# A change to a kernel

A Trainium2 kernel in raw Bass. Each change is traced through the code before it is run; then its result is given, and at the end why.

## The inputs

From the reference program:

~~~python
D_MODEL = 1024
BATCH = 1
SEQ = 256
DEPTH = 2
CHUNK = 64
Q_BLOCK = 128
N_MIXERS = 2
EPS = 1e-6
A_HEADS = 8
A_LAT = 128
IDX_HEADS = 8
IDX_DIM = 64
TOPK_MAX = 256
A_Q_COLS = A_HEADS * A_LAT
A_IN_COLS = A_Q_COLS + A_LAT + IDX_HEADS * IDX_DIM + IDX_DIM + IDX_HEADS
B_HEADS = D_MODEL // 256
B_DK = D_MODEL // B_HEADS
B_DV = 2 * B_DK
B_IN_COLS = 2 * D_MODEL + 2 * (B_HEADS * B_DV)
ROPE_BASE = 10000.0
D_FF = 2816
CONV_W = 3
N_A = (DEPTH + N_MIXERS - 1) // N_MIXERS
N_B = DEPTH // N_MIXERS
DEPTH_2 = 1
D_INNER = 2 * D_MODEL
SSD_HEAD_DIM = 64
SSD_HEADS = D_INNER // SSD_HEAD_DIM
SSD_GROUPS = 4
SSD_HEADS_PER_GROUP = SSD_HEADS // SSD_GROUPS
SSD_STATE = 128
CONV_WIDTH = 4
CHUNK_2 = 128
XBC_WIDTH = D_INNER + 2 * SSD_GROUPS * SSD_STATE
DT_MIN = 0.001
DT_MAX = 0.1
POOL_WINDOWS = (2, 4, 8, 16)
POOL_GROUPS = len(POOL_WINDOWS)
POOL_WIDTH = D_MODEL
POOL_GROUP_WIDTH = POOL_WIDTH // POOL_GROUPS
N_BRANCHES = 2
D_FF_2 = 4 * D_MODEL
N_MOD = 6
NORM_EPS = 1e-5
def setup_inputs(seed=0):
    out = dict(first_inputs(seed))
    for name, value in second_inputs(seed + 1).items():
        if name != "x":
            out[name + "_2"] = value
    return out
def setup_inputs(seed=0):
    import zlib
    import numpy as np
    out = dict(_drawn_inputs(seed))
    spreads = {}
    factors = {'a_q_g': 8.0,
     'a_k_g': 7.49,
     'b_out_g': 5.631,
     'f_conv_b': 4.674,
     'b_ada_2': 3.62,
     'norm_mix_w_2': 2.911,
     'conv_b_2': 36.677,
     'd_skip_2': 156.948,
     'ssd_norm_w_2': 5.224,
     'norm_mlp_w_2': 3.694}
    for name, (base, spread) in spreads.items():
        noise = np.random.default_rng([zlib.crc32(name.encode()), seed]).standard_normal(out[name].shape)
        drawn = base * np.exp(spread * noise) if base else spread * noise
        out[name] = __import__('jax').numpy.asarray(drawn.astype(out[name].dtype))
    for name, factor in factors.items():
        out[name] = (out[name] * factor).astype(out[name].dtype)
    return out
~~~

## The kernel

This version passes the check below. Parts that the changes do not touch are left out, as marked.

~~~python
from contextlib import ExitStack
import numpy as np
import concourse.bass as bass
from concourse import mybir
F32 = mybir.dt.float32
F32R = mybir.dt.float32r
BF16 = mybir.dt.bfloat16
ALU = mybir.AluOpType
ACT = mybir.ActivationFunctionType
AX = mybir.AxisListType
P = 128
SEQ, DM = 256, 1024
# ... lines 13 to 24 left out
RING = 6
SLAB = 8 * P
# ... lines 27 to 47 left out
COL, PARAMS = {}, 0
# ... lines 49 to 51 left out
_widths = [("ident", P), ("ones", P), ("halves", 2), ("dup", P), ("cos", SEQ), ("sin", SEQ), ("decay", HEADS_B * SEEN),
# ... lines 53 to 71 left out
def build(nc, x, stream, ada, c_rows, params, consts, out):
    ctx = ExitStack()
    with ctx:
# ... lines 75 to 78 left out
        w_raw = sb("w_raw", [P, RING, SLAB])
        w_hi = sb("w_hi", [P, RING, SLAB], F32R)
        w_lo = sb("w_lo", [P, RING, SLAB], F32R)
        sb("between", [P, LINE])
        a_hi, a_lo = sb("a_hi", [P, NT, SEQ], F32R), sb("a_lo", [P, NT, SEQ], F32R)
# ... lines 84 to 103 left out
        ps = ctx.enter_context(nc.psum_tensor("ps", [P, 8, 512], F32))
# ... lines 105 to 114 left out
        def const(name, n, rows=P, at=0):
            return con[0:rows, CC[name] + at:CC[name] + at + n]
        def pcol(name, at=0, rows=P, n=1):
            return par[0:rows, COL[name] + at:COL[name] + at + n]
        ident, ones = const("ident", P), const("ones", P)
        small_in, par_in, tables_in, x_in = (sem(n) for n in ("small_in", "par_in", "tables_in", "x_in"))
        w_landed = [sem(f"w_landed{i}") for i in range(RING)]
        w_hi_ready, w_lo_ready = sem("w_hi_ready"), sem("w_lo_ready")
        w_used = sem("w_used")
# ... lines 124 to 143 left out
        def split_hi(act, s, it=None, ds=0):
            act.wait_ge(w_landed[s % RING], val(16 * (s // RING + 1), it, 16 * ds // RING))
            if s >= RING:
                act.wait_ge(w_used, val(s - RING + 1, it, ds))
            act.activation(w_hi[:, s % RING], w_raw[:, s % RING], ACT.Copy).then_inc(w_hi_ready, 1)
        def split_lo(dve, s, it=None, ds=0):
            dve.wait_ge(w_hi_ready, val(s + 1, it, ds))
            dve.tensor_tensor(w_lo[:, s % RING], w_raw[:, s % RING], w_hi[:, s % RING].bitcast(F32),
                              ALU.subtract).then_inc(w_lo_ready, 1)
        def slab_ready(pe, s, it=None, ds=0):
            pe.wait_ge(w_lo_ready, val(s + 1, it, ds))
# ... lines 155 to 158 left out
        def slab_gemm(pe, s, o, hi, lo, it=None, ds=0, first=True, last=True, each=None):
            slab_ready(pe, s, it, ds)
            for k in range(NT):
# ... lines 162 to 164 left out
                mm = mm3(pe, o, w_hi[:, s % RING, t], w_lo[:, s % RING, t], hi[:, k], lo[:, k],
                         first and k == 0, last and k == NT - 1)
            mm.then_inc(w_used, 1)
        def two_slabs(pe, s, outs, hi, lo, each):
            slab_ready(pe, s + 1)
            for k in range(NT):
                each(k)
                t = slice(k * P, (k + 1) * P)
                for i, o in enumerate(outs):
                    n = (s + i) % RING
                    mm = mm3(pe, o, w_hi[:, n, t], w_lo[:, n, t], hi[:, k], lo[:, k], k == 0, k == NT - 1)
                    if k == NT - 1:
                        mm.then_inc(w_used, 1)
        def both_slab(pe, s, bank, both, it=None, ds=0, first=True, last=True):
            slab_ready(pe, s, it, ds)
            for k in range(NT):
                t = slice(k * P, (k + 1) * P)
                pe.matmul(ps[:, bank, :].rearrange("p (i t) -> p i t", i=2), w_hi[:, s % RING, t], both[:, k], start=first and k == 0, stop=False)
                mm = pe.matmul(ps[:, bank, 0:SEQ], w_lo[:, s % RING, t], both[:, k, 0], start=False, stop=last and k == NT - 1)
            mm.then_inc(w_used, 1)
        def down_slab(pe, s, hi, lo, first, last, it=None, ds=0, tiles=range(NT)):
            slab_ready(pe, s, it, ds)
            for m in tiles:
                t = slice(m * P, (m + 1) * P)
                o = ps[:, m // 2, (m % 2) * SEQ:(m % 2 + 1) * SEQ]
                mm = mm3(pe, o, w_hi[:, s % RING, t], w_lo[:, s % RING, t], hi, lo,
# ... lines 191 to 254 left out
        def row_root(act, r, sums, at, bank, n, eps, it=None):
            act.wait_ge(sums, at)
            act.activation(row_y, ps[:, bank, 0:SEQ], ACT.Abs_reciprocal_sqrt, bias=eps_cols[eps], scale=1.0 / n).then_inc(root_ready, 1)
        def row_inv(dve, step, r, bank, n, eps, o, done, it=None):
# ... lines 259 to 272 left out
        def vec_inv(dve, step, v, eps):
# ... lines 274 to 276 left out
            step(dve.tensor_scalar(diag[:, 0], ident, inv_tok[:, 0:1], None, ALU.mult))
            dve.tensor_scalar(diag[:, 1], ident, inv_tok[:, 1:2], None, ALU.mult).then_inc(diag_ready, 1)
        def act_prep_pair(act, v, j, g):
            for m in (2 * j, 2 * j + 1):
                if g:
                    act.wait_ge(res_ready, NT * v + m + 1)
                    act.activation(a_hi[:, m], res[:, m], ACT.Copy, scale=pcol(g, m)).then_inc(a_hi_ready, 1)
            act.wait_ge(res_ready, NT * v + 2 * j + 2)
            act.activation(sq[:, 2 * j:2 * j + 2], res[:, 2 * j:2 * j + 2], ACT.Square).then_inc(sq_ready, 2)
        def act_prep(act, v, m, g):
            act.wait_ge(res_ready, NT * v + m + 1)
            act.activation(a_hi[:, m], res[:, m], ACT.Copy, scale=pcol(g, m)).then_inc(a_hi_ready, 1)
# ... lines 289 to 292 left out
        def vec_prep(dve, v, m, g):
            dve.wait_ge(a_hi_ready, NT * v + m + 1)
            dve.scalar_tensor_tensor(out=a_lo[:, m], in0=res[:, m], scalar=pcol(g, m), in1=a_hi[:, m].bitcast(F32),
# ... lines 296 to 302 left out
        def out_pe(pe, s0, two, hi, lo, taken, base, each=(None, None)):
            for m in range(NT):
# ... lines 305 to 307 left out
                if two:
                    slab_gemm(pe, s0 + 2 * m, o, hi, lo, last=False, each=None if m else each[0])
                    slab_gemm(pe, s0 + 2 * m + 1, o, hi[:, NT:2 * NT], lo[:, NT:2 * NT], first=False, each=None if m else each[1])
                else:
                    slab_gemm(pe, s0 + m, o, hi, lo, each=None if m else each[0])
        def out_act(act, s0, per, v, g):
            load_root_table(act, v)
            for m in range(NT):
                for s in range(s0 + per * m, s0 + per * (m + 1)):
                    hi_ahead(act, s + 4)
                act_prep(act, v, m, g)
        def out_vec(dve, s0, per, v, g, first_dot):
            for m in range(NT):
                for s in range(s0 + per * m, s0 + per * (m + 1)):
                    lo_ahead(dve, s + 3)
                dot(dve, first_dot + m, mod[:, first_dot + m:first_dot + m + 1])
                dve.wait_ge(w_used, s0 + per * (m + 1))
# ... lines 325 to 390 left out
        def attention_pe(pe):
# ... lines 392 to 397 left out
            for m in range(NT):
                if m in (0, 4):
                    pe.wait_ge(x_in if m == 0 else x_in_2, 16)
                for b in range(NB):
                    mm = pe.transpose(x_part(m)[:, b * P:(b + 1) * P], x_tok[:, b, m * P:(m + 1) * P], ident)
# ... lines 403 to 405 left out
            def operand(k):
                pe.wait_ge(a_ready, k + 1)
            def in_slab(n, each=None):
                slab_gemm(pe, n, ps[:, in_bank(n), 0:SEQ], a_hi, a_lo, each=each)
            def key_sums(n):
# ... lines 411 to 413 left out
                for b in range(NB):
# ... lines 415 to 417 left out
                    elif n == 1:
                        pe.matmul(ps[:, 6, 2 + b:3 + b], key_squares[0:IDX_DIM, 1, t], ones[0:IDX_DIM, 0:1], start=True, stop=True)
                        mm = pe.matmul(ps[:, 6, 32 + 8 * b:40 + 8 * b], kw_f[64:72, t], con[64:72, CC["ident"] + 64:CC["ident"] + 72],
# ... lines 421 to 447 left out
            in_slab(0, operand)
# ... lines 449 to 461 left out
            for b in range(NB):
                mm = pe.transpose(ps[:, 2, b * P:(b + 1) * P], c_f[:, b * P:(b + 1) * P], ident)
# ... lines 464 to 491 left out
            def turn(h):
# ... lines 493 to 495 left out
                for c in range(3):
                    mm = pe.transpose(ps[:, 6, c * P:(c + 1) * P], prob[:, h % 2, c * P:(c + 1) * P], ident)
# ... lines 498 to 532 left out
        def attention_act(act):
# ... lines 534 to 538 left out
            def high(m):
                act.wait_ge(turned, m // 2 + 1)
                act.activation(a_hi[:, m], x_part(m), ACT.Copy, scale=pcol("mix_g0", m)).then_inc(a_hi_ready, 1)
# ... lines 542 to 627 left out
            act.activation(table_probe[:, 2:3], ident[:, 0:1], ACT.Exp).then_inc(act_step, 1)
# ... lines 629 to 650 left out
        def attention_vec(dve, step):
# ... lines 652 to 654 left out
            def lower(m):
                dve.wait_ge(a_hi_ready, m // 2 * 2 + 2)
                dve.scalar_tensor_tensor(out=a_lo[:, m], in0=x_part(m), scalar=pcol("mix_g0", m), in1=a_hi[:, m].bitcast(F32),
# ... lines 658 to 691 left out
            for i in range(4):
                ins = dve.tensor_scalar(diag[:, i], ident, rs_root[:, i:i + 1], inv_tok[:, i % 2:i % 2 + 1], ALU.mult, ALU.mult)
# ... lines 694 to 726 left out
            def q_var(bank, at, heads):
                for b in range(NB):
                    ins = dve.tensor_scalar(rs_var[:, heads * b:heads * (b + 1)], ps[:, bank, at + heads * b:at + heads * (b + 1)],
                                            inv_lat[:, b:b + 1], EPS_A, ALU.mult, ALU.add)
                ins.then_inc(var_ready, 1)
            def q_scales(r, h0, heads):
                rsqrt(dve, step, r, NB * heads, rs_root[:, 0:NB * heads])
                for b in range(NB):
                    ins = dve.tensor_scalar(q_scale[:, b, h0:h0 + heads], rs_root[:, heads * b:heads * (b + 1)], inv_tok[:, b:b + 1],
                                            float(LAT ** -0.5), ALU.mult, ALU.mult)
                step(ins)
            for r in range(TOPK // 8):
                src = score if r == 0 else work
                if r == 6:
                    dve.wait_ge(q_sum, 1)
                    q_var(6, 64, EARLY)
                elif r == 7:
                    q_scales(RS_Q, 0, EARLY)
                for b in range(NB):
                    if r:
                        dve.wait_ge(replaced, NB * r + b - 1)
                    dve.max(best[:, b], src[:, q_part[b]]).then_inc(best_ready, 1)
                for b in range(NB):
                    dve.wait_ge(best_ready, NB * r + b + 1)
                    dve.match_replace(work[:, q_part[b]], best[:, b], src[:, q_part[b]], TAKEN).then_inc(replaced, 1)
                if r in (1, 3, 5):
                    split_lo(dve, 12 + r // 2)
            dve.wait_ge(replaced, NB * TOPK // 8)
            step(dve.tensor_scalar(pick, work, (MASKED + TAKEN) / 2, -1e30, ALU.is_gt, ALU.mult))
            def maxima(h):
                dve.wait_ge(logit_ready, h + 1)
                for b in range(NB):
                    if h >= 2:
                        dve.wait_ge(exp_ready, 2 * h - 2)
                    dve.tensor_tensor_reduce(logit[:, h % 2, q_part[b]], ps[:, 4 + h % 2, q_part[b]], pick[:, q_part[b]], 1.0, -3.4e38,
                                             ALU.add, ALU.max, peak[:, h % 2, b:b + 1]).then_inc(logit_used, 1)
                dve.wait_ge(logit_used, 2 * h + 2)
                dve.scalar_tensor_tensor(out=low[:, h % 2], in0=peak[:, h % 2], scalar=-1.0, in1=q_scale[:, :, h],
                                         op0=ALU.mult, op1=ALU.mult).then_inc(low_ready, 1)
            def shares(h):
                dve.wait_ge(exp_ready, 2 * h + 2)
                step(dve.reciprocal(share[:, h % 2], mass[:, h % 2]))
                step(dve.tensor_scalar(prob[:, h % 2, q_part[0]], prob[:, h % 2, q_part[0]], share[:, h % 2, 0:1], None, ALU.mult))
                dve.tensor_scalar(prob[:, h % 2, q_part[1]], prob[:, h % 2, q_part[1]], share[:, h % 2, 1:2], None, ALU.mult).then_inc(prob_ready, 1)
            def out_lo(h):
                dve.wait_ge(o_hi_ready, h + 1)
                dve.tensor_tensor(b_lo[:, h], ps[:, 7, 0:SEQ], b_hi[:, h].bitcast(F32), ALU.subtract).then_inc(o_lo_ready, 1)
            maxima(0)
            maxima(1)
            shares(0)
            split_lo(dve, S_AOUT + 1)
            shares(1)
            maxima(2)
            dve.wait_ge(q_sum, 2)
            q_var(0, 0, HEADS_A - EARLY)
            out_lo(0)
            split_lo(dve, S_AOUT + 2)
            for h in range(1, HEADS_A):
                if h > 1:
                    out_lo(h - 1)
                if h + 1 < HEADS_A:
                    shares(h + 1)
                if h == 3:
                    q_scales(RS_Q_LATE, EARLY, HEADS_A - EARLY)
                if h + 2 < HEADS_A:
                    maxima(h + 2)
                split_lo(dve, S_AOUT + 2 + h)
            out_lo(HEADS_A - 1)
            split_lo(dve, S_AOUT + 2 + HEADS_A)
            add_down(dve, S_AOUT + NT, 1, "ffn_g0", 0)
        UNROLL = 4
        LATER = (FF_PAIRS - 4) // UNROLL
        LOOP_DOTS_AT = (0, 2)
        LOOP_DOTS = len(LOOP_DOTS_AT)
        assert LOOP_DOTS * LATER == FFN_DOTS
        assert (FF_PAIRS - 2) % UNROLL == 0
        top[0] = 0
        up, conv = area(2, 2, SEQ), area(2, 2, SEQ)
        gate, glu = area(2, SEQ), area(2, SEQ)
        f = {n: sem(f"ffn_{n}") for n in ("up_out", "tap", "conv", "gate", "glu", "hi", "operand")}
        def pair_at(s0, p):
# ... lines 808 to 813 stand in the diff
                    pe.wait_ge(f["up_out"], val(2 * FF_PAIRS * L + 2 * (p - 2) + half + 1, it, 2 * UNROLL))
                slab_gemm(pe, pair_at(s0, p) + half, ps[:, 6 - 2 * (p % 2) + half, 0:SEQ], a_hi, a_lo, it, 3 * UNROLL, each=each)
            def up_pair(p, it=None):
                for half in range(2):
                    up_half(p, half, it)
            def down(p, it=None):
                pe.wait_ge(f["operand"], val(FF_PAIRS * L + p + 1, it, UNROLL))
                down_slab(pe, s0 + down_order(p), b_hi[:, p % 4], b_lo[:, p % 4], p == 0, p == FF_PAIRS - 1, it, 3 * UNROLL)
            if L:
                up_half(0, 0, each=ready(a_ready, NT * v)(pe))
                sum_added(pe, v)
                up_half(0, 1)
                up_half(1, 0)
            else:
                two_slabs(pe, s0, [ps[:, 6 + half, 0:SEQ] for half in range(2)], a_hi, a_lo, ready(a_ready, NT * v)(pe))
                up_half(1, 0)
# ... lines 830 to 835 stand in the diff
                for u in range(UNROLL):
                    up_pair(3 + u, it)
                    down(1 + u, it)
            for p in range(3 + UNROLL * LATER, FF_PAIRS):
                up_pair(p)
                down(p - 2)
            down(FF_PAIRS - 2)
            down(FF_PAIRS - 1)
        def ffn_act(act, L, s0, v, next_gain):
            def prm(p, j, it):
                c = COL[f"ffn{L}"] + 8 * p + j
                return par[:, c:c + 1] if it is None else par[:, bass.ds(it * 8 * UNROLL + c, 1)]
            def tap(p, half, it=None):
                act.wait_ge(f["up_out"], val(2 * FF_PAIRS * L + 2 * p + half + 1, it, 2 * UNROLL))
                if p >= 2:
                    act.wait_ge(f["glu"], val(FF_PAIRS * L + p - 1, it, UNROLL))
                act.activation(conv[:, p % 2, half], up[:, p % 2, half], ACT.Identity, bias=prm(p, 6 + half, it),
                               scale=prm(p, 3 * half + 2, it)).then_inc(f["tap"], 1)
            def silu(p, it=None):
                act.wait_ge(f["conv"], val(2 * FF_PAIRS * L + 2 * p + 1, it, 2 * UNROLL))
                act.activation(gate[:, p % 2], conv[:, p % 2, 0], ACT.Silu).then_inc(f["gate"], 1)
            def hi(p, it=None):
                act.wait_ge(f["glu"], val(FF_PAIRS * L + p + 1, it, UNROLL))
                if p >= 2:
                    act.wait_ge(w_used, val(pair_at(s0, p) - 3, it, 3 * UNROLL))
                act.activation(b_hi[:, p % 4], glu[:, p % 2], ACT.Copy).then_inc(f["hi"], 1)
            def pair(p, it=None):
                s, ds = pair_at(s0, p), 0 if it is None else 3 * UNROLL
                if p != 1:
                    hi_ahead(act, s + 4, it, ds)
                if p < FF_PAIRS - 1:
                    hi_ahead(act, s + 5, it, ds)
                if p == 0:
                    norm_root(act, v, EPS_A)
                    act.activation(table_probe[:, 5 + L:6 + L], ident[:, 0:1], ACT.Silu).then_inc(act_step, 1)
                tap(p, 0, it)
                if p == 0 and L == 0:
                    act.wait_ge(cond_in, 16)
                    act.activation(cond_row, cond_row, ACT.Silu).then_inc(cond_ready, 1)
                if 2 <= p < FF_PAIRS - 1:
                    hi_ahead(act, s + 6, it, ds)
                tap(p, 1, it)
                if p == 0:
                    hi_ahead(act, s + 6)
                silu(p, it)
                hi(p, it)
                if p == FF_PAIRS - 1:
                    for n in range(5, 8):
                        hi_ahead(act, s + n)
            act.wait_ge(par_in_2, 16)
            pair(0)
            pair(1)
            with act.Fori(0, LATER) as it:
                for u in range(UNROLL):
                    pair(2 + u, it)
            for p in range(2 + UNROLL * LATER, FF_PAIRS):
                pair(p)
            if L:
                load_root_table(act, v + 1)
            for j in range(NT // 2):
                act_prep_pair(act, v + 1, j, next_gain)
            if not L:
                load_root_table(act, v + 1)
                hi_ahead(act, s0 + 3 * FF_PAIRS + 3)
        def ffn_vec(dve, step, L, s0, v, next_gain):
            def prm(p, j, it):
                c = COL[f"ffn{L}"] + 8 * p + j
                return par[:, c:c + 1] if it is None else par[:, bass.ds(it * 8 * UNROLL + c, 1)]
            def evict(p, half, s, it, ds):
                dve.wait_ge(w_used, val(s + half + 1, it, ds))
                dve.tensor_tensor(up[:, p % 2, half], ps[:, 6 - 2 * (p % 2) + half, 0:SEQ], inv[:, :], ALU.mult).then_inc(f["up_out"], 1)
            def taps(p, half, it):
                dve.wait_ge(f["tap"], val(2 * FF_PAIRS * L + 2 * p + half + 1, it, 2 * UNROLL))
                t = conv[:, p % 2, half]
                u = up[:, p % 2, half]
                step(dve.scalar_tensor_tensor(out=t[:, 1:SEQ], in0=u[:, 0:SEQ - 1], scalar=prm(p, 3 * half + 1, it),
                                              in1=t[:, 1:SEQ], op0=ALU.mult, op1=ALU.add))
                dve.scalar_tensor_tensor(out=t[:, 2:SEQ], in0=u[:, 0:SEQ - 2], scalar=prm(p, 3 * half, it),
                                         in1=t[:, 2:SEQ], op0=ALU.mult, op1=ALU.add).then_inc(f["conv"], 1)
            def product(p, it=None):
                dve.wait_ge(f["conv"], val(2 * FF_PAIRS * L + 2 * p + 2, it, 2 * UNROLL))
                dve.wait_ge(f["gate"], val(FF_PAIRS * L + p + 1, it, UNROLL))
                dve.tensor_tensor(glu[:, p % 2], gate[:, p % 2], conv[:, p % 2, 1], ALU.mult).then_inc(f["glu"], 1)
            def low(p, it=None):
                dve.wait_ge(f["hi"], val(FF_PAIRS * L + p + 1, it, UNROLL))
                dve.tensor_tensor(b_lo[:, p % 4], glu[:, p % 2], b_hi[:, p % 4].bitcast(F32), ALU.subtract).then_inc(f["operand"], 1)
            def first_pairs():
                if L == 0:
                    add_pairs(dve, v)
                lo_ahead(dve, s0 + 3)
                lo_ahead(dve, s0 + 4)
                norm_inv(dve, step, v, EPS_A)
                dve.wait_ge(inv_ready, v)
                evict(0, 0, s0, None, 0)
                evict(0, 1, s0, None, 0)
                lo_ahead(dve, s0 + 5)
                taps(0, 0, None)
                taps(0, 1, None)
                evict(1, 0, s0 + 2, None, 0)
                evict(1, 1, s0 + 2, None, 0)
                product(0)
                lo_ahead(dve, s0 + 6)
# ... lines 938 to 940 left out
                product(1)
            def pair(p, it=None):
                s, ds = pair_at(s0, p), 0 if it is None else 3 * UNROLL
# ... lines 944 to 953 left out
                product(p, it)
# ... lines 955 to 961 left out
            dot0 = L * (ADA_TILES - FFN_DOTS)
            if L == 0:
# ... lines 964 to 974 left out
            if L == 1:
# ... lines 976 to 978 left out
            add_down(dve, s0 + 3 * FF_PAIRS, v + 1, next_gain, 1 + L)
            if L:
                dve.wait_ge(sq_ready, NT * 4 + 4)
                add_squares(dve, 0, 2, 2, ADDED[3])
            else:
                lo_ahead(dve, s0 + 3 * FF_PAIRS + 2)
# ... lines 985 to 1019 left out
        def retention_pe(pe):
            def v_slab(s, i, it):
                slab_ready(pe, s, it, HEAD)
                for kk in range(2):
                    k = 2 * i + kk
                    w = slice(kk * 512, (kk + 1) * 512)
                    for b in range(NB):
                        t = slice(b * P, (b + 1) * P)
                        mm = mm3(pe, ps[:, 4 + b, :], a_hi[:, k, t], a_lo[:, k, t], w_hi[:, s % RING, w], w_lo[:, s % RING, w],
# ... lines 1029 to 1049 left out
            def head(h, it=None):
                for j in range(12):
# ... lines 1052 to 1058 left out
                    elif h == 0 and j == 0:
                        two_slabs(pe, own, [ps[:, i, 0:SEQ] for i in range(2)], a_hi, a_lo, ready(a_ready, 2 * NT)(pe))
                    elif h or j > 1:
                        slab_gemm(pe, own, ps[:, j % 4, 0:SEQ], a_hi, a_lo, it, HEAD)
# ... lines 1063 to 1188 left out
        def mod_act(act):
# ... lines 1190 to 1198 left out
            for m in range(NT):
                act.wait_ge(scaled_ready, m + 1)
                act.activation(a_hi[:, m], gained[:, m], ACT.Identity, bias=mix_shift(m)).then_inc(a_hi_ready, 1)
        def mod_vec(dve, step):
# ... lines 1203 to 1212 left out
            def low(m):
                dve.wait_ge(a_hi_ready, NT * 4 + m + 1)
                dve.scalar_tensor_tensor(out=a_lo[:, m], in0=gained[:, m], scalar=mix_shift(m), in1=a_hi[:, m].bitcast(F32),
# ... lines 1216 to 1248 left out
        part, low_part = area(2, 2, SEQ), area(2, 2, SEQ)
# ... lines 1250 to 1270 left out
        def ssd_pe(pe):
# ... lines 1272 to 1286 left out
            two_slabs(pe, S_DT, [ps[:, 4, 0:SEQ], ps[:, 0, 0:SEQ]], a_hi, a_lo, ready(a_ready, 4 * NT)(pe))
            def slab(j, g, it, each=None):
# ... lines 1289 to 1296 left out
                slab_gemm(pe, S_GRP + GRP * g + j, ps[:, j % 4, 0:SEQ], a_hi, a_lo, it, GRP, each=each)
# ... lines 1298 to 1300 left out
            def group(g, it=None):
# ... lines 1302 to 1311 left out
                def turn_steps():
                    pe.wait_ge(dt_x_ready, 1)
                    for b in range(NB):
                        mm = pe.matmul(ps[:, 5, SSD_HEADS * b:SSD_HEADS * (b + 1)], dt_x[0:SSD_HEADS, b * P:(b + 1) * P],
                                       con[0:SSD_HEADS, CC["ident"]:CC["ident"] + SSD_HEADS], start=True, stop=True)
# ... lines 1317 to 1321 left out
                def own():
                    pe.wait_ge(dt_ready, 1)
                    for b in range(NB):
                        pe.matmul(ps[:, 5, SSD_HEADS * (2 + b):SSD_HEADS * (3 + b)], cum[0:SSD_HEADS, b * P:(b + 1) * P],
                                  con[0:SSD_HEADS, CC["ident"]:CC["ident"] + SSD_HEADS], start=True, stop=True)
# ... lines 1327 to 1329 left out
                def turn():
# ... lines 1331 to 1335 left out
                    for t in range(3):
                        for b in range(NB):
                            pe.transpose(ps[:, 5 + b, t * P:(t + 1) * P], cv[:, 2 + t, b * P:(b + 1) * P], ident)
                    pe.wait_ge(act_done, in_group(6, 6, g, it))
                    for b in range(NB):
                        pe.transpose(ps[:, 5 + b, 3 * P:4 * P], cv[:, 5, b * P:(b + 1) * P], ident).then_inc(x_turned, 1)
# ... lines 1342 to 1354 left out
                def inside(work, at):
                    def each(k):
                        if k == at:
# ... lines 1358 to 1384 left out
            def pools():
                for a in range(2):
                    s = S_POOL + a
                    pe.wait_ge(pooled_operand, 2 * a + 2)
                    slab_ready(pe, s)
                    for n in range(4):
                        for k in range(2):
                            t = slice((2 * n + k) * P, (2 * n + k + 1) * P)
                            i = 4 * a + 2 * (n // 2) + k
                            mm = mm3(pe, ps[:, 4 + 2 * a + n // 2, (n % 2) * SEQ:(n % 2 + 1) * SEQ], w_hi[:, s % RING, t], w_lo[:, s % RING, t],
                                     c_hi[:, i], c_lo[:, i], k == 0, k == 1)
                    mm.then_inc(w_used, 1)
            for m in range(2 * NT):
# ... lines 1398 to 1405 left out
                slab_gemm(pe, gate_at(m), ps[:, m % 4, 0:SEQ], a_hi, a_lo)
# ... lines 1407 to 1428 left out
            out_pe(pe, S_WOUT, False, a_hi, a_lo, res_ready, 5 * NT, (ready(merged_operand, 0)(pe),))
        def ssd_act(act):
# ... lines 1431 to 1533 left out
            def merge_tile(m, it=None):
# ... lines 1535 to 1542 left out
                o = a_hi[:, m] if it is None else a_hi[:, bass.ds(it * 2 + m, 1)].rearrange("p a t -> p (a t)")
# ... lines 1544 to 1557 left out
        def ssd_vec(dve, step):
# ... lines 1559 to 1564 left out
            dve.tensor_copy(head_row[0:SSD_HEADS], con[0:SSD_HEADS, CC["ident"]:CC["ident"] + 2].unsqueeze(2).broadcast_to((SSD_HEADS, 2, P)))
# ... lines 1566 to 1691 left out
            def pool(g):
# ... lines 1693 to 1708 left out
                for t in range(2):
                    ins = dve.tensor_tensor(cur[:, t, 0:16], cur[:, t, 0:16], const("ramp", 16, at=16 * g), ALU.mult)
# ... lines 1711 to 1735 left out
            def merge_tile(m, it=None):
# ... lines 1737 to 1740 left out
                if m < NT - 1:
                    dve.wait_ge(low_parts, val(m + 1, it, 2))
                    for n in range(2):
                        ins = dve.tensor_tensor(part[:, u, n], ps[:, 2 * u + n, 0:SEQ], low_part[:, u, n], ALU.add)
                    ins.then_inc(parts_ready, 1)
                    dve.wait_ge(parts_ready, val(m + 3, it, 2))
                    for n in range(2):
                        ins = dve.tensor_tensor(part[:, u, n], part[:, u, n], tile_gates[n], ALU.mult)
                else:
                    dve.wait_ge(w_used, S_MERGE + 3 * m + 3)
                    for n in range(2):
                        ins = dve.tensor_tensor(part[:, u, n], ps[:, 2 * u + n, 0:SEQ], tile_gates[n], ALU.mult)
                ins.then_inc(parts_gated, 1)
                dve.wait_ge(parts_gated, val(m + 1, it, 2))
                dve.tensor_tensor(merged[:, u], part[:, u, 0], part[:, u, 1], ALU.add).then_inc(merged_ready, 1)
                dve.wait_ge(merged_hi, val(m + 1, it, 2))
                lo, hi = (x[:, m] if it is None else x[:, bass.ds(it * 2 + m, 1)].rearrange("p a t -> p (a t)") for x in (a_lo, a_hi.bitcast(F32)))
# ... lines 1758 to 1799 left out
        def mlp_pe(pe):
            def up_tile(n, it=None, each=None):
                slab_gemm(pe, up_at(n), ps[:, 4 + n % 3, 0:SEQ + 2], c_hi_wide, c_lo_wide, it, 6, each=each)
            def down_block(n, b, it=None):
                s, t, o = down_at(n), slice(b * P, (b + 1) * P), tile_of(n)
                for half in range(2):
                    w = slice(512 * half, 512 * half + 512)
                    mm = mm3(pe, ps[:, 2 * b + half, :], b_hi[:, o, t], b_lo[:, o, t], w_hi[:, s % RING, w], w_lo[:, s % RING, w],
# ... lines 1808 to 1812 left out
            def down(n, it=None):
                pe.wait_ge(hidden_operand, val(n + 1, it, 3))
                slab_ready(pe, down_at(n), it, 6)
                for b in range(NB):
                    down_block(n, b, it)
            def turn_res(r):
                b, half = r // 2, r % 2
                for m in range(4):
                    mm = pe.transpose(ps[:, r, m * P:(m + 1) * P], res[:, 4 * half + m, b * P:(b + 1) * P], ident)
# ... lines 1822 to 1844 left out
            for n in range(MLP_TILES - 4, MLP_TILES):
                pe.wait_ge(hidden_operand, n + 1)
                slab_ready(pe, down_at(n))
# ... lines 1848 to 1951 left out
        def _(sp):
# ... lines 1953 to 1956 left out
            def source(s):
                for s0 in (S_FFN0, S_FFN1):
                    if 4 <= s - s0 < 3 * FF_PAIRS - 2:
                        return s - 2 if (s - s0 - 4) % 3 == 2 else s + 1
                return s
            def load(s, it=None, ds=0):
                slot = s % RING
                if s >= RING:
                    sp.wait_ge(w_lo_ready, val(s - RING + 1, it, ds))
                src = stream[source(s)] if it is None else stream[bass.ds(it * ds + source(s), 1)].rearrange("a p n -> (a p) n")
                sp.dma_start(w_raw[:, slot], src).then_inc(w_landed[slot], 16)
            def load_range(a, b):
                turns = (b - a) // RING
                if turns > 1:
                    with sp.Fori(0, turns) as it:
                        for u in range(RING):
                            load(a + u, it, RING)
                    a += turns * RING
# ... lines 1975 to 1980 left out
            load_range(2, RING)
            load_range(RING, RING + 2)
            sp.dma_start(const("admit", SEEN), consts[:, CC["admit"]:CC["tri"]]).then_inc(admit_in, 16)
            load_range(RING + 2, S_AOUT)
# ... lines 1985 to 1987 left out
            for h in range(HEADS_A):
                slot = (S_AOUT + h) % RING
                sp.wait_ge(w_lo_ready, S_AOUT + h - RING + 1)
# ... lines 1991 to 1993 left out
            for s0 in (S_FFN0, S_FFN1):
                ends += [s0 + 4, s0 + 3 * FF_PAIRS - 2]
            for a, b in zip(ends, ends[1:] + [SLABS]):
# ... lines 1997 to 2099 left out
def _params(a):
    cols = np.zeros((P, PARAMS), np.float32)
    def put(name, rows, at=0):
        rows = np.asarray(rows)
        cols[:rows.shape[-1], COL[name] + at:COL[name] + at + rows.shape[0]] = rows.T
# ... lines 2105 to 2130 left out
    return cols
def _consts():
# ... lines 2133 to 2136 left out
    put("ident", np.eye(P))
# ... lines 2138 to 2173 left out
~~~

## The check

Each version is built for the chip and then run in the instruction-level simulator with its race detector on. The run must end, and the outputs must be finite and agree with the reference within bounds. A version can fail by a data race, a semaphore race, a deadlock, NaN or inf, wrong values, a read of memory that it has not written, or a refusal by the build. The simulator fills memory that was never written with NaN and refuses most reads of bytes that still belong to an earlier tile.

## Change 1, to the kernel above

~~~diff
--- before.py
+++ after.py
@@ -808,6 +808,40 @@
             return s0 + (2 * p if p < 2 else 3 * p - 2)
         def down_order(p):
             return 3 * p + 6 if p < FF_PAIRS - 2 else 2 * FF_PAIRS + p
+        lines = a_hi.rearrange("p m t -> p (m t)"), a_lo.rearrange("p m t -> p (m t)")
+        LEAD = ((), ((12, SEQ), (14, SEQ), (12, SEQ)), ((8, SEQ), (10, SEQ), (8, SEQ), (12, SEQ), (14, SEQ), (12, SEQ)),
+                ((0, 240),), ((0, 224),), ((0, 248),), ((0, P),), ((24, SEQ),), ((16, SEQ),), ((0, 64),))
+        ORDER = (((0, 0, 0), (0, 1, 0), (1, 0, 0)), ((0, 1, 0), (0, 0, 0), (1, 0, 0)), ((1, 0, 0), (0, 0, 0), (0, 1, 0)),
+                 ((0, 0, 0), (1, 0, 0), (0, 1, 0)))
+        APART = ((24, 24, 24), (0, 0, 24), (0, 24, 0), (24, 0, 0), (24, 24, 0), (0, 16, 0), (28, 28, 28), (8, 8, 8), (24, 24, 8))
+        def trial_runs(pe, s):
+            n = s % RING
+            slab_ready(pe, s)
+            o = ps[:, 4, SEQ:2 * SEQ]
+            def part(stage):
+                pe.matmul(o[:, 0:stage], ident, ident[:, 0:stage], start=True, stop=True)
+            def product(k, w, x, off, cols=SEQ):
+                at = k * SEQ + off
+                pe.matmul(o[:, 0:cols], (w_hi, w_lo)[w][:, n, k * P:(k + 1) * P], lines[x][:, at:at + cols], start=True, stop=True)
+            for stage in (32, 56):
+                for lead in LEAD:
+                    part(stage)
+                    for off, cols in lead:
+                        product(1, 0, 0, off, cols)
+                    for k in range(4):
+                        for w, x, off in ORDER[0]:
+                            product(k, w, x, off)
+            for order in ORDER[1:]:
+                for stage in (24, 40, 72):
+                    part(stage)
+                    for k in range(3):
+                        for w, x, off in order:
+                            product(k, w, x, off)
+            for apart in APART:
+                part(48)
+                for k in range(5):
+                    for (w, x, off), more in zip(ORDER[0], apart):
+                        product(k, w, x, more)
         def ffn_pe(pe, L, s0, v):
             def up_half(p, half, it=None, each=None):
                 if p >= 2:
@@ -830,6 +864,8 @@
                 sum_added(pe, v)
             up_half(1, 1)
             pe.wait_ge(inv_ready, v)
+            if not L:
+                trial_runs(pe, pair_at(s0, 2))
             up_pair(2)
             down(0)
             with pe.Fori(0, LATER) as it:
~~~

### Trace

1. Hunks in order.
 - Hunk one, after `down_order`: adds `lines` (flat views of `a_hi` and `a_lo`), the tables `LEAD`, `ORDER`, `APART`, and the function `trial_runs(pe, s)`. It touches `w_hi` and `w_lo` at slot `s % RING`, `ident`, and PSUM `ps[:, 4, SEQ:2 * SEQ]`. It has one wait, through `slab_ready`, and no increment.
 - Hunk two, in `ffn_pe`: for L = 0, calls `trial_runs(pe, pair_at(s0, 2))` between `pe.wait_ge(inv_ready, v)` and `up_pair(2)`.

2. Names and shapes. `a_hi` is `[P, NT, SEQ]` in F32R. NT is 8, since DM is 1024 and P is 128, so each view is `[P, 2048]`. `"p m t -> p (m t)"` merges two adjacent contiguous dimensions. `trial_runs` has its own inner `part` and `product`, which cannot replace the DVE's `product` in `ffn_vec`, as that one is local there. Whether `LEAD`, `ORDER`, `APART` or `lines` collide with a name in a left-out line is not visible.

3. Bounds of the moving operand. In `product`, `at = k * SEQ + off`. First trip: k = 0, off 0, columns 0..255. A lead: k = 1, off 24, columns 280..535. Middle trip: k = 3, columns 768..1023. Largest: `APART` row 28 with k = 4, at 1052, columns 1052..1307, below 2048. The narrowed leads (240, 224, 248, 128, 64) write `o[:, 0:cols]`, at most 256 columns. Stages are 24 to 72, so `ident[:, 0:stage]` stays inside 128. The output is fp32, columns 256..511 of bank 4, so each matmul stays in one 2 KiB bank.

4. Operand types. `w_hi`, `w_lo`, `a_hi` and `a_lo` meet in existing products through `mm3`, and `w_hi` and `a_hi` are declared F32R. `ident` is used as both operands of `part`; it already serves as a matmul moving operand (`con[64:72, CC["ident"] + 64:...]`). All are SBUF operands with a PSUM output, which is what TensorE allows. Every offset is a multiple of four bytes. No build refusal shows here.

5. Are the weight bytes written? s = `pair_at(s0, 2)` = s0 + 3·2 − 2 = s0 + 4. `slab_ready` waits `w_lo_ready` ≥ s0 + 5, and `split_lo` of slab s0 + 4 itself follows `w_hi_ready`. Slot (s0 + 4) % 6 is refilled by `split_hi` only after `w_used` ≥ s0 + 5, an increment made by `up_pair(2)`, which is later on the PE queue. The reads are covered at both ends.

6. Are the activations written? `two_slabs(..., ready(a_ready, NT * v)(pe))` has consumed all eight k tiles earlier on PE, followed by `up_half(1, 0)` and `up_half(1, 1)`. The next writer of `a_hi` is `act_prep_pair` for v + 1, behind `res_ready`, which depends on later PE work. Closed.

7. Deadlock? PE now waits for slab s0 + 4 where `up_pair(2)` would have waited anyway, a few instructions later. On DVE, `lo_ahead(dve, s0 + 3)` and `lo_ahead(dve, s0 + 4)` open `first_pairs` after `add_pairs`, ahead of `norm_inv` and the evictions. By the names, the split of s0 + 4 then precedes `evict(0, 0)`; the body of `lo_ahead` is left out. No semaphore count moves, so later thresholds are unchanged.

8. Bank 4: who else holds it at this moment? Up products go to `ps[:, 6 - 2 * (p % 2) + half, 0:SEQ]`. Pair 0 gives banks 6 and 7; pair 1 gives 4 and 5; pair 2 gives 6 and 7; pair 3 gives 4 and 5. So bank 4, columns 0..255, holds pair 1 half 0, written by `up_half(1, 0)` just before. Is its accumulation open? No: `slab_gemm` ran to `last`. The PSUM page of the Trainium skill says a `start` clears written-bits, not data, so the finished sums survive.

9. Who reads those sums, and when? `evict(1, 0, s0 + 2, None, 0)`: `dve.wait_ge(w_used, val(s + half + 1, ...))`, that is `w_used` ≥ s0 + 3, then a `tensor_tensor` with input `ps[:, 4, 0:SEQ]`, then `.then_inc(f["up_out"], 1)`. It is the third `up_out` increment of layer 0.

10. What holds the trial matmuls back until that read is done? Before the call PE waits `inv_ready` ≥ v and then `w_lo_ready` ≥ s0 + 5. The first is also awaited by DVE right before `evict(0, 0, ...)`, so it is met before any eviction. The second belongs to a split placed ahead of the evictions. Neither implies `up_out` ≥ 3. The ordinary guard, `pe.wait_ge(f["up_out"], val(2 * FF_PAIRS * L + 2 * (p - 2) + half + 1, ...))`, reaches bank 4 only at pair 3: 2·1 + 0 + 1 = 3. `trial_runs` contains no such wait, and it runs before even `up_half(2, 0)`, which would ask for `up_out` ≥ 1.

11. Timing by hand. After `inv_ready`, DVE does two evictions, one weight split, two pairs of taps behind ACT, then `evict(1, 0)`. In that span PE issues the trials: per stage 10 parts + 16 leads + 120 products = 146, twice 292; then 9·(1 + 9) = 90; then 9·(1 + 15) = 144; total 526 matmuls, nearly all 256 columns wide. That stream is far longer than a few DVE instructions, so `evict(1, 0)` reads bank 4 in the middle of it.

12. Do disjoint columns save it? The trial writes columns 256..511 and the eviction reads 0..255, so no byte is shared. The PSUM page of the Trainium skill states that a TensorE write and a VectorE read in one bank and quadrant at once collide even at disjoint columns, and that the reader gets wrong data. Both accesses span all 128 partitions, hence all four quadrants. The suspicion follows through to an unordered bank conflict.

13. Remaining places. `evict(1, 1)` reads bank 5, untouched. `up_pair(3)` writes bank 4 after the trials on the same PE queue, with `start` at k = 0, so leftovers do no harm. Columns 256..511 of bank 4 are read by no printed FFN line. Where `sum_added` and `norm_inv` keep their row sums is left out; `inv_ready` precedes the trials, so that use appears finished.

14. Weighing. Values, shapes, slots and counts hold. The one fault is the missing `up_out` wait: 526 PE writes to bank 4 against the DVE read of `ps[:, 4, 0:SEQ]` by `evict(1, 0)`, ordered by nothing, and overlapping on the expected schedule. The forecast is a PSUM bank conflict reported as a race. The residual chance of passing rests on the check comparing only bytes, since the columns are disjoint. The trials leave outputs otherwise intact, so the version is still meant to give the right result.

Verdict before the run: it fails with a data race (chance of passing: 27 in 100).

### Result

The version failed with a data race.

~~~text
PsumBankConflict: PSUM bank conflict (core 0): DVE READ(ps) and the earlier PE WRITE(ps) both use PSUM bank 4, partitions 0-31, and nothing orders them: the earlier instruction is PE instruction #801 and engine DVE is only synchronized with PE instructions through #737.
Prior Instruction I-1346 :  PE Matmult out=[dt.float32@ps_set+2304:[[4096, 128], [1, 256]]] in=[dt.float32r@a_hi_set+256:[[2048, 128], [1, 256]], dt.float32r@w_hi_set+2176:[[6144, 128], [1, 128]]] start_tensor_calc=True stop_tensor_calc=True tile_size=(128, 128) tile_position=(0, 0) 
Current Instruction I-9535 : DVE TensorTensor wait:S[w_used]>=25 out=[dt.float32@arena_set+512:[[9180, 128], [1, 256]]] in=[dt.float32@ps_set+2048:[[4096, 128], [1, 256]], dt.float32@inv_set:[[256, 128], [1, 256]]] op=AluOpType.mult  update:S[ffn_up_out]++1
~~~

## Trying a fix

Step 10 found this fault. `ps_set+2304` is the trial output, bank 4 column 256; `ps_set+2048` is column 0, read by `evict(1, 0)`. With `w_used` at 25, s0 is 22, and `w_hi_set+2176` is slab 26 in slot 2. PE lacks a wait for `up_out` 3.

~~~diff
--- before.py
+++ after.py
@@ -866,4 +866,5 @@
             pe.wait_ge(inv_ready, v)
             if not L:
+                pe.wait_ge(f["up_out"], 3)
                 trial_runs(pe, pair_at(s0, 2))
             up_pair(2)
~~~

The third `up_out` increment comes from `evict(1, 0)`, so every trial write follows that read. The eviction needs `w_used` 25, already supplied by `up_half(1, 0)`, and the ACT taps of pair 0, which need no later PE work in the printed lines. Pair 3 uses bank 4 afterwards on PE. No count changes. The remaining risk is a left-out wait in `lo_ahead` or `hi_ahead`, or another hidden fault; both look unlikely. Chance of passing: 91 in 100.

The patched version passed the check.

The run confirms that waiting for `up_out` 3 orders the trials after `evict(1, 0)`, that this added wait does not deadlock, and that the check finds no second fault; the patched version was not run on a chip. This is a cure. It gives up the overlap of the trials with the layer's first three evictions and pair 0's taps, and keeps all the trial matmuls. No other printed place needs the same wait.

## Why change 1 failed

The PSUM page of the Trainium skill, already named in step 12, gives the rule by bank and quadrant, so spare columns protect nothing. Before the change, bank 4 was next written by pair 3, whose `up_half` first waits for the increment of the pending eviction. On a chip the read would be harmed where the two overlap in time, which is likely; it was not run there.

The trace in hindsight. The forecast was right. Step 10 decided it, finding that neither `inv_ready` nor `w_lo_ready` implies `up_out` ≥ 3; step 12 supplied the bank rule.

The result settles step 14's doubt: between two engines in PSUM the checker compares bank and quadrant, not bytes. Step 7 rested on the left-out body of `lo_ahead`, step 13 on left-out row-sum lines, and step 11 estimated the overlap without durations. The message needs no overlap in time, only a missing order.

To carry over. When added matmuls borrow spare columns of a PSUM bank, find every VectorE or ScalarE access, read or write, to any column of that bank in the same quadrants, and check that waits order each one before or after the borrowed writes, directly or through other engines.
